# A change to a kernel

A Trainium2 kernel in raw Bass. Each change is traced through the code before it is run; then its result is given, and at the end why.

## The inputs

From the reference program:

~~~python
D_MODEL = 1024
BATCH = 1
SEQ = 512
DEPTH = 2
N_META = 16
CHUNK = 128
EPS = 1e-6
SSD_HEADS = 16
SSD_HEAD_DIM = 64
SSD_INNER = SSD_HEADS * SSD_HEAD_DIM
SSD_GROUPS = 4
SSD_STATE = 128
SSD_CONV = 4
SSD_XBC = SSD_INNER + 2 * SSD_GROUPS * SSD_STATE
RET_HEADS = 4
RET_QK_DIM = 256
RET_V_DIM = 256
RET_QK_WIDTH = RET_HEADS * RET_QK_DIM
RET_WIDTH = RET_HEADS * RET_V_DIM
SB_HEADS = 16
SB_HEAD_DIM = 64
SB_WIDTH = SB_HEADS * SB_HEAD_DIM
LRU_WIDTH = 1024
LRU_BLOCKS = 8
LRU_BLOCK = LRU_WIDTH // LRU_BLOCKS
LRU_CONV = 4
LRU_C = 8.0
FFN_DIM = 2816
FFN_CONV = 3
MIX0_IN = SSD_INNER + SSD_XBC + SSD_HEADS + 2 * RET_QK_WIDTH + 2 * RET_WIDTH
MIX0_OUT = SSD_INNER + RET_WIDTH
MIX1_IN = 3 * SB_WIDTH + 2 * LRU_WIDTH
MIX1_OUT = SB_WIDTH + LRU_WIDTH
kernel_name = 'hybrid_ssd_retention_stickbreak_rglru_block'
~~~

The reference program's inputs, by name, type and shape:

~~~text
x: float32 [1, 512, 1024]
meta_tokens: float32 [16, 1024]
l0_mix_norm: float32 [1024]
l0_w_in: float32 [1024, 7184]
l0_ssd_conv_w: float32 [4, 2048]
l0_ssd_conv_b: float32 [2048]
l0_ssd_dt_bias: float32 [16]
l0_ssd_a_log: float32 [16]
l0_ssd_d: float32 [16]
l0_ssd_norm: float32 [1024]
l0_ret_norm: float32 [1024]
l0_w_out: float32 [2048, 1024]
l0_ffn_norm: float32 [1024]
l0_ffn_w_in: float32 [1024, 5632]
l0_ffn_conv_w: float32 [3, 5632]
l0_ffn_conv_b: float32 [5632]
l0_ffn_w_out: float32 [2816, 1024]
l1_mix_norm: float32 [1024]
l1_w_in: float32 [1024, 5120]
l1_lru_conv_w: float32 [4, 1024]
l1_lru_conv_b: float32 [1024]
l1_lru_wa: float32 [8, 128, 128]
l1_lru_ba: float32 [1024]
l1_lru_wx: float32 [8, 128, 128]
l1_lru_bx: float32 [1024]
l1_lru_lambda: float32 [1024]
l1_w_out: float32 [2048, 1024]
l1_ffn_norm: float32 [1024]
l1_ffn_w_in: float32 [1024, 5632]
l1_ffn_conv_w: float32 [3, 5632]
l1_ffn_conv_b: float32 [5632]
l1_ffn_w_out: float32 [2816, 1024]
final_norm: float32 [1024]
~~~

## The kernel

This version passes the check below. Parts that the changes do not touch are left out, as marked.

~~~python
import concourse.bass as bass
from concourse import mybir
from contextlib import ExitStack
P = 128
D_MODEL, SEQ, N_META = 1024, 512, 16
T = SEQ + N_META
H2 = T // 2
FROM_MIX1, FROM_CONV1, FROM_OUT = 12, 14, N_META
KD = D_MODEL // P
EPS = 1e-6
SSD_HEADS, SSD_GROUPS, HEAD = 16, 4, 64
HPG = SSD_HEADS // SSD_GROUPS
RET_HEADS = 4
# ... lines 14 to 19 left out
NT = 5
SZ = [P, P, P, P, T - 4 * P]
WJ = [T - P * j for j in range(NT)]
OFF = [sum(WJ[:j]) for j in range(NT)]
CAUSAL = sum(WJ)
FULL = OFF[4]
# ... lines 26 to 33 stand in the diff
COLS = {}
_n = 0
# ... lines 36 to 43 left out
NORMS = ("mix0", "ffn0", "mix1", "ffn1", "final")
# ... lines 45 to 56 left out
def wait_count(eng, sem, n):
    if isinstance(n, int) and n <= 0:
        return
    eng.wait_ge(sem, n)
class Chain:
    def __init__(self, eng, sem):
        self.eng, self.sem, self.base, self.n = eng, sem, 0, 0
    def link(self, ins):
        ins.then_inc(self.sem, 1)
        self.n += 1
        self.eng.wait_ge(self.sem, self.base + self.n)
    def enter(self, i, lo, per):
        self.saved, self.per = self.base + self.n, per
        self.base, self.n = self.saved + per * (i - lo), 0
    def leave(self, lo, hi):
        assert self.n == self.per, f"{self.n} links in the loop's body, not {self.per}"
        self.base, self.n = self.saved + self.per * (hi - lo), 0
def build(nc, x_h, vec_h, cst_h, dec_h, w_dt, w_ssd, w_ret, w_out0, w_fi0, w_fo0, w_l1, w_out1, w_fi1, w_fo1,
# ... lines 75 to 78 left out
    with ctx:
        def sb(name, shape, dt=f32, where=ctx):
            return where.enter_context(nc.sbuf_tensor(name, shape, dt))
        def sem(name):
            return ctx.enter_context(nc.semaphore(name))
# ... lines 84 to 88 left out
        wlo = [sb(f"wlo{s}", [P, KH * P], f32r) for s in range(2)]
        vec = sb("vec", [P, NCOL])
# ... lines 91 to 96 stand in the diff
        acc = sb("acc", [P, T])
        rstd = sb("rstd", [P, T])
        eps_col = sb("eps_col", [P, 1])
# ... lines 100 to 102 left out
        idle_g, idle_v, idle_a = (sb(n, [P, 6]) for n in ("idle_g", "idle_v", "idle_a"))
        def scope():
            return ExitStack()
        with scope() as mix:
            yT = sb("yT", [P, 16, T], f32, mix)
# ... lines 108 to 110 left out
            gr = sb("gr", [P, 2, T], f32, mix)
            with scope() as s1:
                xcv = sb("xcv", [P, 4, T], f32, s1)
                zc = sb("zc", [P, 2, T], f32, s1)
                xs = sb("xs", [P, 2, T], f32, s1)
                yb = sb("yb", [P, 2, T], f32, s1)
                dcol = sb("dcol", [P, 2 * SSD_GROUPS], f32, s1)
                x_dt = sb("x_dt", [P, NT, 256], f32, s1)
                cbs = sb("cbs", [P, CAUSAL], f32, s1)
                dec = [sb(f"dec{s}", [P, CAUSAL], f32, s1) for s in range(HPG)]
# ... lines 121 to 124 left out
                csr, one_row = (gr[0:SSD_HEADS, n, :] for n in range(2))
                aexp = sb("aexp", [SSD_HEADS, 1], f32, s1)
            with scope() as s2:
                rq = sb("rq", [P, 2, T], f32, s2)
                rk = sb("rk", [P, 2, T], f32, s2)
# ... lines 130 to 142 stand in the diff
                q_turned, k_turned = (sb(n, [P, T], f32, s3) for n in ("q_turned", "k_turned"))
                vs, gt, xc, tr = vr[:, 0, :], vr[:, 1, :], gr[:, 0, :], gr[:, 1, :]
                ubx = ub[:, 0, :]
                gw = [sb(f"gw{s}", [P, 2 * P], f32, s3) for s in range(2)]
                sv_tok = [sb(f"sv_tok{s}", [P, NT, P], f32, s3) for s in range(2)]
# ... lines 148 to 157 left out
                ge, ti, la = ub[:, 1, 3:3 + T], sq[:, 0, :], sq[:, 1, :]
# ... lines 159 to 169 left out
        sp_ = ctx.enter_context(nc.psum_tensor("small", [P, 4, 512], f32))
        def halves(ap, t0=0):
            return ap[:, t0:T].rearrange("p (h t) -> p h t", h=2)
        def gout(s, t0=0):
# ... lines 174 to 176 left out
        cs_d = nc.dram_tensor("cs_scratch", [SSD_HEADS, T], f32, kind="Internal").ap()
        raw_in = [sem(f"raw_in{s}") for s in range(2)]
        hi_done, lo_done, unit_done = sem("hi_done"), sem("lo_done"), sem("unit_done")
        hn_free = sem("hn_free")
        pair_free = [sem(f"pair_free{s}") for s in range(2)]
        vec_in, const_in = sem("vec_in"), sem("const_in")
# ... lines 183 to 189 stand in the diff
        final_done, out_done = sem("final_done"), sem("out_done")
        fgain_done, fsum_done, froot_done, finv_done, fbc_done = (
            sem(n) for n in ("fgain_done", "fsum_done", "froot_done", "finv_done", "fbc_done"))
        dtx0_done, dtl_done, aexp_done, cs_done, cs_out = (sem(n) for n in ("dtx0_done", "dtl_done", "aexp_done", "cs_done", "cs_out"))
        dtx_done, dtT_done, dtok_done, bc_in = sem("dtx_done"), sem("dtT_done"), sem("dtok_done"), sem("bc_in")
        conv_done, silu_done, txs_done, xdt_done = (
            sem(n) for n in ("conv_done", "silu_done", "txs_done", "xdt_done"))
        cb_done, cbs_done = sem("cb_done"), sem("cbs_done")
        arg_done, e_done, cbm_done, m_done, y_done, yz_done = (
            sem(n) for n in ("arg_done", "e_done", "cbm_done", "m_done", "y_done", "yz_done"))
        ysq_done, ysum_done, ysums_done, yln_done, yrs_done, yout_done = (
# ... lines 201 to 208 stand in the diff
        z_done, l_done, spf_done, suf_done, wb_done, w_done, pv_done = (
            sem(n) for n in ("z_done", "l_done", "spf_done", "suf_done", "wb_done", "w_done", "pv_done"))
        lm_done, tvs_done, svmain_done, svtok_done, ysb_done, gu_done, gth_done, ylru_done = (
            sem(n) for n in ("lm_done", "tvs_done", "svmain_done", "svtok_done", "ysb_done", "gu_done", "gth_done", "ylru_done"))
        sum_done, sphi_done, later_done, lathi_done, latlo_done = (
            sem(n) for n in ("sum_done", "sphi_done", "later_done", "lathi_done", "latlo_done"))
        turned_in = sem("turned_in")
        prep_done, spl_done, spl_ln, zero_done = sem("prep_done"), sem("spl_done"), sem("spl_ln"), sem("zero_done")
        block = ctx.enter_context(nc.Block())
        @block.sync
        def _(sp):
            def unit(w, src, kt=KD):
                wait_count(sp, lo_done, w.v - 1)
                sp.dma_start(raw[w.par][:, 0:kt * P], src).then_inc(raw_in[w.par], 16)
# ... lines 223 to 286 left out
        def _(pe):
# ... lines 288 to 319 left out
            def to_tokens(src, bank0, done):
                for i in range(NT):
                    for c in range(2):
# ... lines 323 to 347 stand in the diff
                if k == 6:
                    pe.wait_ge(const_in, 16)
# ... lines 350 to 360 left out
            def ssd_small(g, step):
                if step == 0:
                    pe.wait_ge(silu_done, g + 1)
                    wait_count(pe, yln_done, g)
# ... lines 365 to 387 stand in the diff
                for h in range(2):
                    ins = pe.matmul(sp_[:, 3 * (1 - h), 0:H2], ones, acc[:, h * H2:(h + 1) * H2], start=True, stop=True)
# ... lines 390 to 395 left out
                    hgemm(At(6, g, W_SSD + c), At(6, g, T_SSD + c), after=ssd_back(g - 2) if later else None)
                    ssd_small(g - 1, c)
# ... lines 398 to 419 stand in the diff
                if c < 5:
                    ssd_small(SSD_GROUPS - 1, c)
# ... lines 422 to 431 left out
            def project(wb, tb, rhs_hi, rhs_lo, kt, ready, per=2, t0=0):
                def tile(i, s, first_pair):
                    for kh in range(per):
                        gemm(At(2 * per, i, wb + per * s + kh), At(2, i, tb + s), rhs_hi, rhs_lo, k0=kh * kt, kt=kt,
                             first=kh == 0, last=kh == per - 1, ready=ready if first_pair and s == 0 else None,
                             t0=t0)
# ... lines 438 to 452 left out
            def scores(n, b, e, behind=None):
                if e == 0:
                    pe.wait_ge(turned_in, 64 * (n + 1))
                for j, q0, w, bk, c0, _ in PIECES:
                    if e == 1 and c0 == 0:
                        pe.wait_ge(wb_done, 3 * n + bk + 1)
                    at = HEAD * (e if bk == 0 else 1 - e)
                    kk, qq = (ks[b], qs[b]) if bk == 0 else (k_turned, q_turned)
                    pe.matmul(sp_[0:SZ[j], bk, c0:c0 + w], kk[at:at + HEAD, P * j:P * j + SZ[j]],
# ... lines 462 to 471 stand in the diff
                    pe.wait_ge(svtok_done, n + 1)
                for k, (bk, c0, w, at) in enumerate(OWN_BANKS):
                    pe.wait_ge(sphi_done, 3 * head + k + 1)
                    pe.matmul(sp_[:, bk, c0:c0 + w], neg_r[:, 0, :], sp_hi[:, at:at + w], start=False, stop=True,
                              skip_group_check=True)
                pe.wait_ge(spf_done, head + 1)
                for bk, c0, w, at in OWN_BANKS:
                    pe.matmul(sp_[:, bk, c0:c0 + w], neg_r[:, 0, :], sp_lo[:, at:at + w], start=False, stop=True,
                              skip_group_check=True)
                pe.wait_ge(lathi_done, 3 * head + 3)
                for bk, c0, w, _, part in LATER_BANKS:
                    pe.matmul(sp_[:, bk, c0:c0 + w], neg_r[:, 1, :], later_hi[part][:, 0:w], start=False, stop=True,
                              skip_group_check=True)
# ... lines 485 to 491 left out
            def values_first(n, b):
                pe.wait_ge(w_done, n + 1)
                for e in range(2):
                    c = head_rows(e)
                    pe.matmul(sp_[c, 1, FIRST], sv_tok[b][:, 0, c], wts[e][:, 0:N_META], start=False, stop=True,
                              skip_group_check=True)
            def values(n, b):
                for j in range(NT):
                    q0 = max(N_META, P * j)
                    for e in range(2):
                        c = head_rows(e)
                        ins = pe.matmul(sp_[c, 3, q0 - N_META:512], sv_tok[b][0:SZ[j], j, c],
                                        wts[e][0:SZ[j], OFF[j] + q0 - P * j:OFF[j] + WJ[j]], start=j == 0,
                                        stop=j == NT - 1, skip_group_check=True)
                ins.then_inc(pv_done, 1)
            def gates(n, b, half_n):
# ... lines 508 to 518 stand in the diff
                for i in range(4):
                    pe.transpose(sp_[:, 3, P * i:P * (i + 1)], vs[:, P * i:P * (i + 1)], ident)
                for e, (bk, c0) in enumerate(V_LAST):
                    ins = pe.matmul(sp_[0:SZ[4], bk, c0:c0 + HEAD], vs[:, 512:T], ident[:, HEAD * e:HEAD * (e + 1)],
# ... lines 523 to 544 left out
            def l1_block(i, b, freed=None):
                for c in range(5):
                    def after(k):
                        l1_small(i, b, c, k)
                    hgemm(At(10, i, W_L1 + 5 * (b + 1) + c), At(10, i, T_L1 + 5 * (b + 1) + c), after=after,
                          t0=l1_from(c), freed=freed if c == 4 else None)
# ... lines 551 to 590 left out
        def _(act):
# ... lines 592 to 643 left out
            def ssd_small(g, step):
# ... lines 645 to 662 left out
                if step == 6:
                    act.wait_ge(ysums_done, g + 1)
                    for h in range(2):
                        ins = act.activation(acc[:, h * H2:(h + 1) * H2], sp_[:, 3 * (1 - h), 0:H2], ACT.Ln,
                                             scale=1.0 / 256, bias=eps_col[:, 0:1])
                    ins.then_inc(yln_done, 1)
                if step == 7:
                    act.wait_ge(yln_done, g + 1)
                    act.activation(acc[:], acc[:], ACT.Exp, scale=-0.5).then_inc(yrs_done, 1)
            def decay(g, h):
# ... lines 673 to 675 left out
                act.activation(e[0:SZ[4], FULL:CAUSAL], e[0:SZ[4], FULL:CAUSAL], ACT.Exp).then_inc(e_done, 1)
# ... lines 677 to 702 left out
            with act.Fori(2, SSD_GROUPS) as g:
                ssd_stage(g)
            def ret_gate(r, c):
                t = At(8, r, T_RET + 6 + c)
# ... lines 707 to 717 stand in the diff
                    ssd_small(SSD_GROUPS - 1, 0)
                if c in back:
# ... lines 720 to 742 left out
            def y_early(L, wb):
                for k, y in enumerate(EARLY[L]):
                    if k < KD - 1:
                        act.wait_ge(hn_free, (KD - 1) * (RET_HEADS - 2 + L) + k + 1)
                    else:
                        act.wait_ge(unit_done, wb)
                    act.activation(hn_hi[:, k, :], yT[:, y, :], ACT.Copy).then_inc(yhi_done, 1)
                split_hi(At(0, 0, wb + 1))
            def y_late(L, wb):
                for k, y in enumerate(LATE[L]):
                    act.activation(y_hi[:, k, :], yT[:, y, :], ACT.Copy).then_inc(yhi_done, 1)
                    if k == 5:
# ... lines 755 to 763 stand in the diff
                        split_hi(At(2, i, wb + s + 2))
                    if per == 2 and (following or not last):
# ... lines 766 to 775 left out
                    else:
                        act.wait_ge(sq_done, KD * n + m + 1)
                        act.activation(hT[:, m, N_META:T], hT[:, m, N_META:T], ACT.Copy,
                                       scale=pcol(NORMS[n], m)).then_inc(fgain_done, 1)
# ... lines 780 to 786 left out
            def ffn_in(wb, tb, L):
                n = slice(FROM_CONV1 * L, T)
                def gate(i):
                    act.wait_ge(cg_done, KF * L + i)
                    act.activation(cg[:, n], cg[:, n], ACT.Silu).then_inc(sg_done, 1)
                def hid(i):
                    act.wait_ge(hidf_done, KF * L + i)
                    act.activation(hid_hi[:, i - 1, n], hidf[:, n], ACT.Copy).then_inc(hhi_done, 1)
# ... lines 795 to 817 left out
            def soft(n, e, between, behind=None):
                act.wait_ge(z_done, 2 * n + e + 1)
# ... lines 820 to 827 left out
                for b, w, at in reversed(BANKS):
                    act.activation(lbuf[:, at:at + w], lbuf[:, at:at + w], ACT.Ln, bias=1.0).then_inc(l_done, 1)
                if behind is not None:
                    behind()
                for k, (b, w, at) in enumerate(reversed(BANKS)):
# ... lines 833 to 835 left out
                    act.activation(sp_hi[:, at:at + w], spb[:, at:at + w], ACT.Copy).then_inc(sphi_done, 1)
                act.wait_ge(later_done, 2 * n + e + 1)
                for _, _, w, at, part in LATER_BANKS:
                    act.activation(later_hi[part][:, 0:w], later[:, at:at + w], ACT.Copy).then_inc(lathi_done, 1)
            def load_exp():
                act.activation(idle_a[:, 0:1], eps_col[:], ACT.Exp)
            def weigh(n, e):
                act.wait_ge(suf_done, 2 * n + e + 1)
                wait_count(act, pv_done, n)
                for b, w, at in BANKS:
                    ins = act.activation(wts[e][:, at:at + w], sp_[:, b, 0:w], ACT.Exp)
                    if e == 0 and b < 2:
                        ins.then_inc(wb_done, 1)
                ins = act.activation(wts[e][0:SZ[4], FULL:CAUSAL], sp_[0:SZ[4], 2, 416:432], ACT.Exp)
                ins.then_inc(wb_done if e == 0 else w_done, 1)
# ... lines 851 to 860 stand in the diff
                act.activation(lt[:], tr, ACT.Tanh, scale=nsp_col(n), bias=nsp_col(n))
                act.activation(la, tr, ACT.Exp, scale=nsp_col(n), bias=nsp_col(n)).then_inc(la_done, 1)
                act.wait_ge(gu_done, n + 1)
                act.activation(ge, ge, ACT.Tanh, scale=GELU_C).then_inc(gth_done, 1)
            def l1_v(n, b):
                act.wait_ge(tvs_done, n + 1)
                wait_count(act, pv_done, n - 1)
                act.activation(sv_tok[b][:, 0:4, :], sp_[:, 3, :].rearrange("p (i c) -> p i c", c=P),
                               ACT.Copy).then_inc(svmain_done, 1)
# ... lines 870 to 876 left out
            def l1_heads_out(n):
                act.wait_ge(pv_done, n + 1)
                act.activation(yT[:, n, N_META:T], sp_[:, 3, :], ACT.Copy).then_inc(ysb_done, 1)
            def hb_col(gate, n):
                return hb[:, gate, bass.ds(n, 1)]
# ... lines 882 to 885 left out
            def lru_root(n):
                act.wait_ge(lb_done, n + 1)
                act.activation(lb[:], lb[:], ACT.Sqrt, scale=0.25).then_inc(root1_done, 1)
# ... lines 889 to 943 left out
            act.activation(frs[:], sp_[:, 0, 0:4], ACT.Sqrt, scale=1.0 / D_MODEL,
                           bias=eps_col[:, 0:1]).then_inc(froot_done, 1)
        @block.vector
        def _(ve):
# ... lines 948 to 958 left out
            def add_squares(n, m, s, first=False):
# ... lines 960 to 963 left out
                else:
                    ve.wait_ge(acc_done, KD * n + m)
                    ve.tensor_tensor(acc[:], acc[:], sq[:, s, :], ALU.add).then_inc(acc_done, 1)
# ... lines 967 to 977 left out
            def conv(dst, src, taps, w0, b0, link, done, t0=0):
                dst = dst[:, t0:T] if t0 else dst
# ... lines 980 to 984 left out
                ins.then_inc(done, 1)
# ... lines 986 to 988 left out
            ve.memset(eps_col[:], EPS).then_inc(prep_done, 1)
# ... lines 990 to 998 left out
                add_squares(0, m, m % 2, first=m == 0)
# ... lines 1000 to 1005 stand in the diff
            ve.wait_ge(unit_done, 1)
            ve.tensor_tensor(halves(dtx), sp_[0:16, 2:4, 0:H2], halves(rstd[0:16, :]),
                             ALU.mult).then_inc(dtx0_done, 1)
            ve.wait_ge(dtx0_done, 1)
            ve.tensor_scalar(dtx, dtx, pcol("ssd_dtb", rows=16), None, ALU.add).then_inc(dtx_done, 1)
# ... lines 1011 to 1017 left out
            def ssd_conv(g, c):
# ... lines 1019 to 1023 left out
                else:
                    wait_count(ve, cb_done, g)
# ... lines 1026 to 1039 left out
            def weigh_pair(g, c):
                for h in (2 * c, 2 * c + 1):
                    ve.wait_ge(e_done, HPG * g + h + 1)
                    ve.wait_ge(cbm_done, g + 1)
                    e = dec[h]
                    ve.tensor_tensor(e[:, 0:FULL], e[:, 0:FULL], cbs[:, 0:FULL], ALU.mult)
                    ve.tensor_tensor(e[0:SZ[4], FULL:CAUSAL], e[0:SZ[4], FULL:CAUSAL], cbs[0:SZ[4], FULL:CAUSAL],
                                     ALU.mult).then_inc(m_done, 1)
# ... lines 1048 to 1057 stand in the diff
                ve.tensor_tensor(acc[:], xs[:, 0, :], xs[:, 1, :], ALU.add).then_inc(ysum_done, 1)
            def norm_out(g):
# ... lines 1060 to 1072 left out
            for c in range(5):
# ... lines 1074 to 1085 left out
                if c == 0:
# ... lines 1087 to 1090 left out
                    ve.tensor_tensor_scan(csr, one_row, dtl, 0.0, ALU.mult, ALU.add).then_inc(cs_done, 1)
                    for e in range(2):
                        rows = slice(HEAD * e, HEAD * (e + 1))
# ... lines 1094 to 1148 left out
            def ret_tile(r, c):
                if c < 2:
                    wait_count(ve, rot_done, 2 * r - 1)
                elif c < 4:
                    wait_count(ve, rot_done, 2 * r)
# ... lines 1154 to 1160 stand in the diff
                ve.wait_ge(pair_free[t.par], t.half + 1)
                wait_count(ve, sc_done, r)
                cos, sin = rope[:, 0, :], rope[:, 1, :]
                ve.tensor_tensor(rt[:], src[:, 1, :], sin, ALU.mult)
                link(ve.tensor_tensor(dst[:, 0, :], src[:, 0, :], cos, ALU.mult))
                link(ve.tensor_tensor(dst[:, 0, :], dst[:, 0, :], rt[:], ALU.subtract))
                ve.tensor_tensor(rt[:], src[:, 1, :], cos, ALU.mult)
# ... lines 1168 to 1205 stand in the diff
                    split_lo(At(8, r, W_RET + c + 1))
                    if c == 0:
                        ret_tile(r - 1, 7)
                        if isinstance(r, int) and r == 1:
                            rotate(0, rq, qr, 1, ch.link)
                            ve.wait_ge(rot_done, 1)
# ... lines 1212 to 1233 stand in the diff
                ve.wait_ge(yhi_done, count + k + 1)
                ve.tensor_tensor(dst_lo[:, k, :], yT[:, y, :], dst_hi[:, k, :].bitcast(f32),
                                 ALU.subtract).then_inc(ylo_done, 1)
# ... lines 1237 to 1247 left out
            def add_tile(w, t, m, t0=0):
                ve.wait_ge(unit_done, w.v + 1)
                ve.tensor_tensor(halves(hT[:, m, :], t0), gout(t.par, t0), halves(hT[:, m, :], t0), ALU.add)\
                  .then_inc(pair_free[t.par], 1)
            y_early(0, lambda: ret_tile(RET_HEADS - 1, 7))
            split_lo(At(0, 0, W_OUT0 + 1))
# ... lines 1254 to 1261 stand in the diff
                        split_lo(At(2, i, wb + s + 2))
                    if per == 2 and (following or not last):
# ... lines 1264 to 1278 left out
            def ffn_in(wb, tb, L):
                t0 = FROM_MIX1 * L
# ... lines 1281 to 1465 left out
            ve.wait_ge(fgain_done, KD)
            for m in range(KD):
# ... lines 1468 to 1474 stand in the diff
            def mask(buf, done):
                for j in range(NT):
                    blk = buf[0:SZ[j], OFF[j]:OFF[j] + SZ[j]]
                    ins = po.affine_select(out=blk, in_=blk, compare_op=ALU.is_ge, fill=0.0, base=0,
                                           pattern=[[1, SZ[j]]], channel_multiplier=-1)
                ins.then_inc(done, 1)
            po.wait_ge(prep_done, 1)
# ... lines 1482 to 1497 stand in the diff
            po.memset(gt[:, 0:FROM_MIX1], 0.0)
            po.memset(ubx[:, 0:3], 0.0)
            for gap in (slice(WJ[1], LATER1), slice(LATER1 + WJ[2], LATER2), slice(LATER2 + WJ[3], LATER3)):
                po.memset(later[:, gap], 0.0)
            po.memset(spb[:, FULL:CAUSAL], 0.0)
            po.memset(sp_lo[:, FULL:CAUSAL].bitcast(f32), 0.0)
            po.memset(sp_hi[:, FULL:CAUSAL].bitcast(f32), 0.0).then_inc(zero_done, 1)
def kernel(**inputs):
# ... lines 1506 to 1521 left out
    def rows(v):
# ... lines 1523 to 1552 left out
    z0, x0, b0, c0 = 0, 1024, 2048, 2560
    dt0, q0 = 3072, 3088
# ... lines 1555 to 1561 left out
        rows = w.reshape(16, P, D_MODEL)
        return np.concatenate([units(rows[list(half)].reshape(-1, D_MODEL), oc, [KD])
                               for half in (EARLY[layer], LATE[layer])])
    gate = np.ascontiguousarray(np.concatenate([a["l1_lru_wa"], a["l1_lru_wx"]], 2))
# ... lines 1566 to 1578 left out
~~~

## The check

Each version is built for the chip and then run in the instruction-level simulator with its race detector on. The run must end, and the outputs must be finite and agree with the reference within bounds. A version can fail by a data race, a semaphore race, a deadlock, NaN or inf, wrong values, a read of memory that it has not written, or a refusal by the build. The simulator fills memory that was never written with NaN and refuses most reads of bytes that still belong to an earlier tile.

## Change 1, to the kernel above

~~~diff
--- before.py
+++ after.py
@@ -26,8 +26,14 @@
 PIECES = [(0, 0, 512, 0, 0, 0), (0, 512, 16, 1, 0, 512), (1, 128, 400, 1, 16, 528),
           (2, 256, 272, 2, 0, 928), (3, 384, 144, 2, 272, 1200), (4, 512, 16, 2, 416, 1344)]
 BANKS = [(0, 512, 0), (1, 416, 512), (2, 416, 928)]
+RET_PIECES = [(0, 0, 288, 0, 0, 0), (0, 288, 240, 1, 0, 288), (1, 128, 400, 2, 0, 528),
+              (2, 256, 272, 1, 240, 928), (3, 384, 144, 0, 288, 1200), (4, 512, 16, 0, 432, 1344)]
+SSD_OUT = (((0, 256, 0), (256, 272, 3)), ((0, 256, 1), (256, 272, 2)))
+RET_OUT = (((0, 256, 0, 0), (256, 272, 1, 0)), ((0, 256, 0, 256), (256, 272, 2, 0)))
+RET_SUMS = ((0, 296, 3, 0), (296, 232, 1, 272))
 V_LAST = ((1, 416), (2, 432))
 FIRST = slice(480, 480 + 16)
+GATE_PIECES = (((0, 280, 0, 0), (280, 248, 1, 0)), ((0, 280, 2, 0), (280, 248, 1, 248)))
 LATER1, LATER2, LATER3, LATER = 528, 928, 1200, 1216
 OWN_BANKS = [(2, 0, 432, 928), (1, 0, 416, 512), (0, 0, 512, 0)]
 LATER_BANKS = [(2, P, 288, LATER2, 2), (1, 0, 416, 384, 1), (0, P, 384, 0, 0)]
@@ -91,6 +97,7 @@
         cst = sb("cst", [P, 5 * P])
         ident_b = sb("ident_b", [P, P], mybir.dt.bfloat16)
         never = sb("never", [P, P], mybir.dt.bfloat16)
+        never2 = sb("never2", [P, 432], mybir.dt.bfloat16)
         neg_r = sb("neg_r", [P, 2, P], f32r)
         ident, ones = cst[:, 0:P], cst[:, P:2 * P]
         sq = sb("sq", [P, 2, T])
@@ -130,13 +137,11 @@
                 rt = sb("rt", [P, T], f32, s2)
                 v_tok = sb("v_tok", [P, NT, 256], f32, s2)
                 sdec = sb("sdec", [P, CAUSAL], f32, s2)
-                o_tok = sb("o_tok", [P, NT, 256], f32, s2)
+                osq = sb("osq", [P, 2, T], f32, s2)
                 rope = sb("rope", [P, 2, T], f32, s2)
                 rdec = sb("rdec", [P, RET_HEADS, T], f32, s2)
                 stats = sb("stats", [P, NT, 6], f32, s2)
                 mv = sb("mv", [P, NT, 2], f32, s2)
-                ret_rs = sb("ret_rs", [P, NT], f32, s2)
-                ret_nh = sb("ret_nh", [P, NT], f32, s2)
             with scope() as s3:
                 qs = [sb(f"qs{s}", [P, T], f32, s3) for s in range(2)]
                 ks = [sb(f"ks{s}", [P, T], f32, s3) for s in range(2)]
@@ -183,7 +188,7 @@
         h_in = [sem(f"h_in{c}") for c in range(KD // 2)]
         sq_done, acc_done, ssq_done, root_done = (sem(n) for n in ("sq_done", "acc_done", "ssq_done", "root_done"))
         rstd_done, nhi_done, nlo_done = sem("rstd_done"), sem("nhi_done"), sem("nlo_done")
-        v_seq, a_seq, g_seq = sem("v_seq"), sem("a_seq"), sem("g_seq")
+        v_seq, a_seq = sem("v_seq"), sem("a_seq")
         yhi_done, ylo_done = sem("yhi_done"), sem("ylo_done")
         cg_done, cu_done, sg_done = sem("cg_done"), sem("cu_done"), sem("sg_done")
         hidf_done, hhi_done, hlo_done = sem("hidf_done"), sem("hhi_done"), sem("hlo_done")
@@ -201,8 +206,9 @@
             sem(n) for n in ("ysq_done", "ysum_done", "ysums_done", "yln_done", "yrs_done", "yout_done"))
         tab_in, rot_done, tv_done, vtok_done, sc_done, sdec_done = (
             sem(n) for n in ("tab_in", "rot_done", "tv_done", "vtok_done", "sc_done", "sdec_done"))
-        o_done, mv_done, rrs_done, on_done, tro_done, yret_done, gs_done = (
-            sem(n) for n in ("o_done", "mv_done", "rrs_done", "on_done", "tro_done", "yret_done", "gs_done"))
+        o_done, osq_done, osum_done, osums_done, oln_done, ors_done, yg_done, yret_done, gs_done = (
+            sem(n) for n in ("o_done", "osq_done", "osum_done", "osums_done", "oln_done", "ors_done", "yg_done",
+                             "yret_done", "gs_done"))
         gw_in = [sem(f"gw_in{s}") for s in range(2)]
         xc_done, gates_done, tri_done, la_done, lb_done, root1_done = (
             sem(n) for n in ("xc_done", "gates_done", "tri_done", "la_done", "lb_done", "root1_done"))
@@ -323,25 +329,11 @@
                         ins = pe.transpose(sp_[0:SZ[i], bank0 + i // 2, (i % 2) * 256 + c * P:(i % 2) * 256 + (c + 1) * P],
                                            src[:, c, P * i:P * i + SZ[i]], ident)
                 ins.then_inc(done, 1)
-            def to_channels(src, done):
-                for i in range(NT):
-                    for c in range(2):
-                        dst = sp_[:, 2 * c, P * i:P * i + P] if i < 4 else sp_[:, 2 * c + 1, 0:SZ[4]]
-                        ins = pe.transpose(dst, src[0:SZ[i], i, c * P:(c + 1) * P], ident[0:SZ[i], 0:SZ[i]])
-                ins.then_inc(done, 1)
-            def causal(keys, queries, done, once=False):
-                for j, q0, n, b, c0, _ in PIECES:
+            def causal(keys, queries, done, pieces):
+                for j, q0, n, b, c0, _ in pieces:
                     for d, (kk, qq) in enumerate(zip(keys, queries)):
                         ins = pe.matmul(sp_[0:SZ[j], b, c0:c0 + n], kk[:, P * j:P * j + SZ[j]], qq[:, q0:q0 + n],
-                                        start=(d == 0) if not once else c0 == 0, stop=d == len(keys) - 1,
-                                        skip_group_check=once)
-                if done is not None:
-                    ins.then_inc(done, 1)
-            def mix_values(wt, val, dst, done):
-                for i in range(NT):
-                    for j in range(i + 1):
-                        at = OFF[j] + P * (i - j)
-                        ins = pe.matmul(dst(i), wt[0:SZ[j], at:at + SZ[i]], val(j), start=j == 0, stop=j == i)
+                                        start=d == 0, stop=d == len(keys) - 1)
                 ins.then_inc(done, 1)
             gemm(At(0, 0, W_DT), At(0, 0, T_DT), hn_hi, hn_lo, ready=(nlo_done, 0), psum=sp_[:, 2:4, :])
             def norm_first(k):
@@ -365,23 +357,21 @@
                     to_tokens(xs, 1, txs_done)
                 if step == 1:
                     pe.wait_ge(xdt_done, g + 1)
-                    causal([xcv[:, 2, :]], [xcv[:, 3, :]], cb_done)
+                    causal([xcv[:, 2, :]], [xcv[:, 3, :]], cb_done, PIECES)
                 if step in (3, 4):
                     ssd_values(g, step - 3)
             def ssd_values(g, c):
                 pe.wait_ge(m_done, HPG * g + 2 * c + 2)
-                for e in range(2):
-                    rows = slice(HEAD * e, HEAD * (e + 1))
-                    pe.matmul(sp_[rows, c, 0:N_META], x_dt[:, 0, P * c + HEAD * e:P * c + HEAD * (e + 1)],
-                              dec[2 * c + e][:, 0:N_META], start=True, stop=True, skip_group_check=True)
                 for j in range(NT):
-                    q0 = max(N_META, P * j)
-                    for e in range(2):
-                        rows = slice(HEAD * e, HEAD * (e + 1))
-                        ins = pe.matmul(sp_[rows, 3 - c, q0 - N_META:512],
-                                        x_dt[0:SZ[j], j, P * c + HEAD * e:P * c + HEAD * (e + 1)],
-                                        dec[2 * c + e][0:SZ[j], OFF[j] + q0 - P * j:OFF[j] + WJ[j]], start=j == 0,
-                                        stop=j == NT - 1, skip_group_check=True)
+                    for q0, n, b in SSD_OUT[c]:
+                        at, skip = max(q0, P * j), max(P * j - q0, 0)
+                        if skip >= n:
+                            continue
+                        for e in range(2):
+                            rows = slice(HEAD * e, HEAD * (e + 1))
+                            ins = pe.matmul(sp_[rows, b, skip:n], x_dt[0:SZ[j], j, P * c + HEAD * e:P * c + HEAD * (e + 1)],
+                                            dec[2 * c + e][0:SZ[j], OFF[j] + at - P * j:OFF[j] + q0 + n - P * j],
+                                            start=j == 0, stop=P * (j + 1) >= min(q0 + n, T), skip_group_check=True)
                 ins.then_inc(y_done, 1)
             def ssd_sums(g):
                 pe.wait_ge(ysum_done, g + 1)
@@ -398,22 +388,34 @@
             ssd_stage(1)
             with pe.Fori(2, SSD_GROUPS) as g:
                 ssd_stage(g)
+            def ret_values(c):
+                for j in range(NT):
+                    for q0, n, b, c0 in RET_OUT[c]:
+                        at, skip = max(q0, P * j), max(P * j - q0, 0)
+                        if skip < n:
+                            ins = pe.matmul(sp_[:, b, c0 + skip:c0 + n], v_tok[0:SZ[j], j, c * P:(c + 1) * P],
+                                            sdec[0:SZ[j], OFF[j] + at - P * j:OFF[j] + q0 + n - P * j], start=j == 0,
+                                            stop=P * (j + 1) >= min(q0 + n, T), skip_group_check=True)
+                return ins
             def ret_small(r, step):
                 if step == 0:
                     wait_count(pe, yret_done, r)
                     pe.wait_ge(pair_free[(T_RET + 5) % 2], (T_RET + 5) // 2 + 1 + 4 * r)
                     to_tokens(vr, 0, tv_done)
-                if step == 1:
+                if step == 2:
                     pe.wait_ge(vtok_done, r + 1)
                     pe.wait_ge(rot_done, 2 * (r + 1))
-                    causal([rk[:, 0, :], rk[:, 1, :]], [rq[:, 0, :], rq[:, 1, :]], sc_done)
-                if step == 3:
+                    causal([rk[:, 0, :], rk[:, 1, :]], [rq[:, 0, :], rq[:, 1, :]], sc_done, RET_PIECES)
+                if step == 4:
                     pe.wait_ge(sdec_done, r + 1)
-                    mix_values(sdec, lambda j: v_tok[0:SZ[j], j, :],
-                               lambda i: sp_[0:SZ[i], i // 2, (i % 2) * 256:(i % 2) * 256 + 256], o_done)
+                    for c in range(2):
+                        ret_values(c).then_inc(o_done, 1)
                 if step == 5:
-                    pe.wait_ge(on_done, r + 1)
-                    to_channels(o_tok, tro_done)
+                    pe.wait_ge(osum_done, r + 1)
+                    for t0, n, b, c0 in RET_SUMS:
+                        ins = pe.matmul(sp_[:, b, c0:c0 + n], ones, acc[:, t0:t0 + n], start=True, stop=True,
+                                        skip_group_check=True)
+                    ins.then_inc(osums_done, 1)
             for c in range(8):
                 hgemm(At(8, 0, W_RET + c), At(8, 0, T_RET + c),
                       after=ssd_back({0: SSD_GROUPS - 2, 6: SSD_GROUPS - 1}[c]) if c in (0, 6) else None)
@@ -462,10 +464,11 @@
                               qq[at:at + HEAD, q0:q0 + w], start=c0 == 0, stop=True, skip_group_check=True)
                 if behind is not None:
                     behind()
-                for j, _, _, bk, c0, _ in (PIECES[0], *PIECES[2:]):
-                    ins = pe.matmul(sp_[0:SZ[j], bk, c0:c0 + SZ[j]], ident_b[0:SZ[j], 0:SZ[j]],
-                                    never[0:SZ[j], 0:SZ[j]], start=False, stop=True, skip_group_check=True)
-                ins.then_inc(z_done, 1)
+                for j, _, _, bk, c0, _ in (PIECES[0], PIECES[2]):
+                    pe.matmul(sp_[:, bk, c0:c0 + P], ident_b[:], never[:], start=False, stop=True,
+                              skip_group_check=True)
+                pe.matmul(sp_[:, 2, 0:432], ident_b[:], never2[:], start=False, stop=True,
+                          skip_group_check=True).then_inc(z_done, 1)
             def suffix(n, e):
                 head = 2 * n + e
                 if e == 0:
@@ -508,11 +511,10 @@
                 wait_count(pe, w_done, n)
                 pe.wait_ge(xc_done, n + 1)
                 pe.wait_ge(gw_in[b], 16 * (half_n + 1))
-                for gate, (b0, b1, c1) in enumerate(((0, 1, 0), (2, 1, 16))):
-                    pe.matmul(sp_[:, b0, 0:512], gw[b][:, gate * P:(gate + 1) * P], xc[:, 0:512],
-                              start=True, stop=True)
-                    ins = pe.matmul(sp_[:, b1, c1:c1 + 16], gw[b][:, gate * P:(gate + 1) * P], xc[:, 512:T],
-                                    start=True, stop=True)
+                for gate, pieces in enumerate(GATE_PIECES):
+                    for t0, w, bk, c0 in pieces:
+                        ins = pe.matmul(sp_[:, bk, c0:c0 + w], gw[b][:, gate * P:(gate + 1) * P], xc[:, t0:t0 + w],
+                                        start=True, stop=True, skip_group_check=True)
                 ins.then_inc(gates_done, 1)
             def v_out(n):
                 wait_count(pe, ysb_done, n - 1)
@@ -707,11 +709,22 @@
                 act.wait_ge(pair_free[t.par], t.half + 1)
                 act.activation(gr[:, c, :], gr[:, c, :], ACT.Silu).then_inc(gs_done, 1)
             def ret_small(r, step):
-                if step == 1:
-                    act.wait_ge(tv_done, r + 1)
-                    wait_count(act, o_done, r)
-                    act.activation(v_tok[:, 0:4, :].rearrange("p (b i) c -> p b (i c)", b=2), sp_[:, 0:2, :], ACT.Copy)
-                    act.activation(v_tok[0:SZ[4], 4, :], sp_[0:SZ[4], 2, 0:256], ACT.Copy).then_inc(vtok_done, 1)
+                if step == 5:
+                    wait_count(act, osum_done, r)
+                    for c in range(2):
+                        act.wait_ge(o_done, 2 * r + c + 1)
+                        for q0, n, b, c0 in RET_OUT[c]:
+                            ins = act.activation(osq[:, c, q0:q0 + n], sp_[:, b, c0:c0 + n], ACT.Square)
+                        ins.then_inc(osq_done, 1)
+                    act.activation(idle_a[:, 2:3], eps_col[:], ACT.Ln)
+                if step == 6:
+                    act.wait_ge(osums_done, r + 1)
+                    for t0, n, b, c0 in RET_SUMS:
+                        ins = act.activation(acc[:, t0:t0 + n], sp_[:, b, c0:c0 + n], ACT.Ln, scale=1.0 / 256,
+                                             bias=eps_col[:, 0:1])
+                    ins.then_inc(oln_done, 1)
+                    act.wait_ge(oln_done, r + 1)
+                    act.activation(acc[:], acc[:], ACT.Exp, scale=-0.5).then_inc(ors_done, 1)
             for c in range(8):
                 back = {0: SSD_GROUPS - 2, 6: SSD_GROUPS - 1}
                 if c == 0:
@@ -755,9 +768,9 @@
                         split_hi(At(0, 0, wb + 1))
             y_early(0, W_OUT0)
             ret_gate(RET_HEADS - 1, 1)
-            ret_small(RET_HEADS - 1, 1)
             for c in range(1, 8):
                 split_hi(At(0, 0, W_OUT0 + c + 1))
+                ret_small(RET_HEADS - 1, c)
             def project(wb, tb, kt, n, per=2, following=True):
                 def tile(i, s, m, last=False):
                     if per == 1 and not last:
@@ -851,10 +864,10 @@
             def l1_gates(n):
                 act.wait_ge(gates_done, n + 1)
                 wait_count(act, lm_done, n)
-                for dst, gate, (b0, b1, c1) in ((tr, 0, (0, 1, 0)), (ti, 1, (2, 1, 16))):
-                    act.activation(dst[:, 0:512], sp_[:, b0, 0:512], ACT.Tanh, scale=0.5, bias=hb_col(gate, n))
-                    ins = act.activation(dst[:, 512:T], sp_[:, b1, c1:c1 + 16], ACT.Tanh, scale=0.5,
-                                         bias=hb_col(gate, n))
+                for gate, dst in enumerate((tr, ti)):
+                    for t0, w, bk, c0 in GATE_PIECES[gate]:
+                        ins = act.activation(dst[:, t0:t0 + w], sp_[:, bk, c0:c0 + w], ACT.Tanh, scale=0.5,
+                                             bias=hb_col(gate, n))
                 ins.then_inc(tri_done, 1)
                 wait_count(act, ylru_done, n)
                 act.wait_ge(tri_done, n + 1)
@@ -1000,6 +1013,10 @@
             ve.wait_ge(const_in, 16)
             ve.tensor_copy(ident_b[:], ident)
             ve.tensor_copy(never[:], cst[:, 4 * P:5 * P])
+            ch.link(ve.memset(never2[:], 0.0))
+            for j, _, _, bk, c0, _ in PIECES:
+                if bk == 2:
+                    ve.tensor_copy(never2[0:SZ[j], c0:c0 + SZ[j]], cst[0:SZ[j], 4 * P:4 * P + SZ[j]])
             ve.tensor_copy(neg_r[:], cst[:, 2 * P:4 * P].rearrange("p (a c) -> p a c", a=2))
             split_lo(At(6, 0, W_SSD + 1))
             invert(0)
@@ -1048,10 +1065,10 @@
             def take(g, c):
                 ve.wait_ge(y_done, 2 * g + c + 1)
                 skip = dcol[:, bass.ds(2 * g + c, 1)]
-                ve.scalar_tensor_tensor(yb[:, c, 0:N_META], xs[:, c, 0:N_META], skip, sp_[:, c, 0:N_META], ALU.mult,
-                                        ALU.add)
-                ch.link(ve.scalar_tensor_tensor(yb[:, c, N_META:T], xs[:, c, N_META:T], skip, sp_[:, 3 - c, :],
-                                                ALU.mult, ALU.add))
+                for q0, n, b in SSD_OUT[c]:
+                    ins = ve.scalar_tensor_tensor(yb[:, c, q0:q0 + n], xs[:, c, q0:q0 + n], skip, sp_[:, b, 0:n], ALU.mult,
+                                                  ALU.add)
+                ch.link(ins)
                 ve.tensor_tensor(yb[:, c, :], yb[:, c, :], zc[:, c, :], ALU.mult).then_inc(yz_done, 1)
             def add_pair(g):
                 ve.wait_ge(ysq_done, 2 * g + 2)
@@ -1154,7 +1171,7 @@
                 elif c < 6:
                     wait_count(ve, tv_done, r)
                 else:
-                    wait_count(ve, yret_done, r)
+                    wait_count(ve, yg_done, r)
                 evacuate(At(8, r, W_RET + c), At(8, r, T_RET + c), halves((qr, kr, vr, gr)[c // 2][:, c % 2, :]))
             def rotate(r, dst, src, last_tile, link):
                 t = At(8, r, T_RET + last_tile)
@@ -1168,38 +1185,44 @@
                 link(ve.tensor_tensor(dst[:, 1, :], src[:, 0, :], sin, ALU.mult))
                 ve.tensor_tensor(dst[:, 1, :], dst[:, 1, :], rt[:], ALU.add).then_inc(rot_done, 1)
             def ret_small(r, step):
-                if step == 2:
+                if step == 1:
+                    ve.wait_ge(tv_done, r + 1)
+                    wait_count(ve, o_done, 2 * r)
+                    v_in = [sp_[0:SZ[i], i // 2, (i % 2) * 256:(i % 2) * 256 + 256] for i in range(NT)]
+                    for i in range(NT):
+                        ins = ve.bn_stats(stats[0:SZ[i], i, :], v_in[i])
+                    ch.link(ins)
+                    ve.tensor_copy(idle_v[:, 0:1], eps_col[:])
+                    for i in range(NT):
+                        ins = ve.bn_aggr(mv[0:SZ[i], i, :], stats[0:SZ[i], i, :])
+                    ch.link(ins)
+                    ve.tensor_copy(idle_v[:, 1:2], eps_col[:])
+                    for i in range(NT):
+                        ins = ve.tensor_scalar(v_tok[0:SZ[i], i, :], v_in[i], mv[0:SZ[i], i, 0:1], None, ALU.subtract)
+                    ins.then_inc(vtok_done, 1)
+                if step == 3:
                     ve.wait_ge(sc_done, r + 1)
-                    wait_count(ve, o_done, r)
-                    for j, q0, n, b, c0, at in PIECES:
+                    for j, q0, n, b, c0, at in RET_PIECES:
                         d0 = q0 - P * j
                         ins = ve.tensor_tensor(sdec[0:SZ[j], at:at + n], sp_[0:SZ[j], b, c0:c0 + n],
                                                rdec[0:SZ[j], r, d0:d0 + n], ALU.mult)
                     ins.then_inc(sdec_done, 1)
-                if step == 4:
-                    ve.wait_ge(o_done, r + 1)
-                    wait_count(ve, tro_done, r)
-                    for i in range(NT):
-                        ins = ve.bn_stats(stats[0:SZ[i], i, :], sp_[0:SZ[i], i // 2, (i % 2) * 256:(i % 2) * 256 + 256])
-                    ch.link(ins)
-                    ve.tensor_copy(idle_v[:, 0:1], eps_col[:])
-                    for i in range(NT):
-                        ins = ve.bn_aggr(mv[0:SZ[i], i, :], stats[0:SZ[i], i, :])
-                    ins.then_inc(mv_done, 1)
-                    ve.wait_ge(rrs_done, r + 1)
-                    for i in range(NT):
-                        ins = ve.tensor_scalar(o_tok[0:SZ[i], i, :], sp_[0:SZ[i], i // 2, (i % 2) * 256:(i % 2) * 256 + 256],
-                                               mv[0:SZ[i], i, 0:1], ret_rs[0:SZ[i], i:i + 1], ALU.subtract, ALU.mult)
-                    ins.then_inc(on_done, 1)
-                if step == 6:
+                if step == 5:
+                    ve.wait_ge(osq_done, 2 * (r + 1))
+                    ve.tensor_tensor(acc[:], osq[:, 0, :], osq[:, 1, :], ALU.add).then_inc(osum_done, 1)
                     ve.wait_ge(gs_done, 2 * (r + 1))
-                    ve.wait_ge(tro_done, r + 1)
                     for c in range(2):
                         gain = pcol("ret_norm", 2 * r + c)
-                        ve.scalar_tensor_tensor(yT[:, 8 + 2 * r + c, 0:512], sp_[:, 2 * c, :], gain, gr[:, c, 0:512],
-                                                ALU.mult, ALU.mult)
-                        ins = ve.scalar_tensor_tensor(yT[:, 8 + 2 * r + c, 512:T], sp_[:, 2 * c + 1, 0:16], gain,
-                                                      gr[:, c, 512:T], ALU.mult, ALU.mult)
+                        for q0, n, b, c0 in RET_OUT[c]:
+                            ins = ve.scalar_tensor_tensor(yT[:, 8 + 2 * r + c, q0:q0 + n], sp_[:, b, c0:c0 + n], gain,
+                                                          gr[:, c, q0:q0 + n], ALU.mult, ALU.mult)
+                    ins.then_inc(yg_done, 1)
+                if step == 7:
+                    ve.wait_ge(ors_done, r + 1)
+                    ve.wait_ge(yg_done, r + 1)
+                    for c in range(2):
+                        y = yT[:, 8 + 2 * r + c, :]
+                        ins = ve.tensor_tensor(y, y, acc[:], ALU.mult)
                     ins.then_inc(yret_done, 1)
             def ret_stage(r):
                 for c in range(8):
@@ -1212,22 +1235,21 @@
                             rotate(0, rk, kr, 3, ch.link)
                     else:
                         ret_tile(r, c - 1)
-                    if c == 2:
+                    ret_small(r - 1, c)
+                    if c == 4:
                         rotate(r, rq, qr, 1, ch.link)
-                    if c == 4:
+                    if c == 6:
                         rotate(r, rk, kr, 3, ch.link)
-                    ret_small(r - 1, c)
             for c in range(8):
                 ssd_slot(SSD_GROUPS - 1, c, At(8, 0, W_RET + c + 1),
                          lambda t: ssd_tile(SSD_GROUPS - 1, 5) if t < 0 else ret_tile(0, t), lambda t: None)
                 if c in (1, 7):
                     norm_out({1: SSD_GROUPS - 2, 7: SSD_GROUPS - 1}[c])
             ve.wait_ge(yout_done, SSD_GROUPS)
-            ve.memset(ret_nh[:], -0.5).then_inc(prep_done, 1)
             ve.wait_ge(tab_in, 32)
             ret_stage(1)
             with ve.Fori(2, RET_HEADS) as r:
-                ch.enter(r, 2, 7)
+                ch.enter(r, 2, 8)
                 ret_stage(r)
             ch.leave(2, RET_HEADS)
             def y_low(dst_hi, dst_lo, k, y, count):
@@ -1254,8 +1276,7 @@
             for c in range(1, 8):
                 split_lo(At(0, 0, W_OUT0 + c + 1))
                 add_tile(At(0, 0, W_OUT0 + c - 1), At(0, 0, T_OUT0 + c - 1), c - 1)
-                if c in (2, 4, 6):
-                    ret_small(RET_HEADS - 1, c)
+                ret_small(RET_HEADS - 1, c)
             def project(wb, tb, kt, n, per=2, following=True, t0=0):
                 def tile(i, s, m, last=False):
                     if per == 1 and not last:
@@ -1468,7 +1489,6 @@
                 ve.tensor_tensor(yT[:, m, N_META:T], hT[:, m, N_META:T], sp_[:, 1, :], ALU.mult).then_inc(final_done, 1)
         @block.gpsimd
         def _(po):
-            ch = Chain(po, g_seq)
             def await_count(sem_, n, k=0):
                 po.wait_ge(sem_, n)
                 po.tensor_tensor(idle_g[:, k:k + 1], eps_col[:], eps_col[:], ALU.mult)
@@ -1482,16 +1502,6 @@
             with po.Fori(0, SSD_GROUPS) as g:
                 await_count(cbs_done, g + 1)
                 mask(cbs, cbm_done)
-            po.wait_ge(prep_done, 2)
-            with po.Fori(0, RET_HEADS) as r:
-                ch.enter(r, 0, 1)
-                await_count(mv_done, r + 1, 5)
-                po.tensor_scalar(ret_rs[:, 0:4], mv[:, 0:4, 1], 1.0, EPS, ALU.mult, ALU.add)
-                ch.link(po.tensor_scalar(ret_rs[0:SZ[4], 4:5], mv[0:SZ[4], 4:5, 1], 1.0, EPS, ALU.mult, ALU.add))
-                po.tensor_tensor(ret_rs[:, 0:4], ret_rs[:, 0:4], ret_nh[:, 0:4], ALU.pow)
-                po.tensor_tensor(ret_rs[0:SZ[4], 4:5], ret_rs[0:SZ[4], 4:5], ret_nh[0:SZ[4], 4:5],
-                                 ALU.pow).then_inc(rrs_done, 1)
-            ch.leave(0, RET_HEADS)
             po.wait_ge(nlo_done, 3 * KD)
             for s in range(2):
                 po.memset(qs[s][:, 0:FROM_MIX1], 0.0)
~~~

### Trace

1. The diff, hunk by hunk.
- Tables: `RET_PIECES`, `SSD_OUT`, `RET_OUT`, `RET_SUMS` and `GATE_PIECES` re-place results in the four `sp_` banks.
- Buffers: `never2` is added, `o_tok` gives way to `osq`, and `ret_rs` and `ret_nh` go.
- Semaphores: `g_seq`, `mv_done`, `rrs_done`, `on_done` and `tro_done` go; `osq_done`, `osum_done`, `osums_done`, `oln_done`, `ors_done` and `yg_done` arrive.
- PE: `causal` takes pieces, `ssd_values` uses `SSD_OUT`, and `ret_values` plus a sums step replace `mix_values` and `to_channels`. `scores` masks bank 2 with one matmul, and `gates` uses `GATE_PIECES`.
- ACT: steps 5 and 6 of `ret_small`, the tail loop, and `l1_gates`.
- DVE: `never2`, `take`, steps 1, 3, 5 and 7 of `ret_small`, rotations moved to c = 4 and 6, and chain size 8.
- GpSimd: the power loop goes.

2. Is the table arithmetic right? `WJ` is 528, 400, 272, 144, 16, so `OFF` is 0, 528, 928, 1200, 1344. `RET_PIECES` fills bank 0 at 0:288, 288:432 and 432:448; bank 1 at 0:240 and 240:512; bank 2 at 0:400. Its last fields 0, 288, 528, 928, 1200, 1344 tile `sdec` without a gap. Both contraction matmuls of a piece run back to back with `start=d == 0`, so a later clear hits only finished sums. This closes.

3. Does `ret_values` accumulate rightly? For the piece (0, 256), j=0 writes 256 columns and j=1 writes 128:256, with stop at 256 ≥ 256. For (256, 272), j=0, 1, 2 write all 272, j=3 writes 128:272 and j=4 writes 256:272 from `sdec[0:16, 1344:1360]`. Channel c=1 starts in bank 0 and clears the written-bits of c=0's columns there, but c=0 has ended and its data stay. Values close.

4. Is the mathematics kept? Step 1 subtracts each value token's mean over 256 channels. The mixing is linear, so the output minus its mean is unchanged. The sum of squares times 1/256 plus EPS, `Ln`, then `Exp` with scale -0.5 gives the inverse root. `yret` multiplies gain, gate and that factor. This closes.

5. Does the DVE chain count match? `rotate` links three times, twice per stage, which is 6. Step 1 links twice, giving 8, and `ch.enter(r, 2, 8)` agrees. `never2` adds one link outside a loop. GpSimd's `prep_done` wait for 2 is removed along with the second increment.

6. Can a stage block? At c=2 PE waits `rot_done` 2(r+1) for the previous head, rotated in the earlier stage at c=4 and 6. `rotate` waits `sc_done` r, given at c=2, before c=4. `o_done` rises by 2 a head, and DVE waits 2r before rewriting `v_tok`. At c=5 the chain is PE `o_done`, ACT `osq_done`, DVE `osum_done`, PE `osums_done`; each producer stands earlier or needs nothing later. The PE and ACT loop calls are left out; nothing printed closes a cycle.

7. Which engines hold bank 0 in step 4? PE runs `for c in range(2): ret_values(c).then_inc(o_done, 1)` with no wait between. `RET_OUT[0]` puts c=0 in bank 0 at 0:256 and `RET_OUT[1]` puts c=1 in bank 0 at 256:512. ACT waits `act.wait_ge(o_done, 2 * r + c + 1)`; for r=0, c=0 that is 1. It then reads `sp_[:, 0, 0:256]` by `Square`. PE at that time is issuing c=1: j=0 into bank 0 at 256:512, j=0 into bank 2, then j=1 into bank 0 at 384:512. Nothing orders that Square with those writes. All four quadrants are used by both. The columns differ, but the Trainium skill's PSUM page says two engines on one bank and quadrant collide even at disjoint columns, with no arbitration. This is a conflict.

8. Is bank 1 any better in step 5? PE waits only `osum_done` r+1, then `RET_SUMS` writes bank 1 at 272:504. DVE raises `osum_done` and next reads `sp_[:, 1, 0:272]` for `yT`, after `gs_done`, with only `yg_done` behind it. PE waits on no `yg_done`. ACT in step 6 also waits only `osums_done` before its `Ln` of bank 1, so it too may meet DVE there. These are further unordered pairs on one bank.

9. Does the rest of the code keep banks apart? `SSD_OUT` gives c=0 banks 0 and 3 and c=1 banks 1 and 2, so `take(g, 0)` beside `ssd_values(g, 1)` shares none. `ssd_sums` uses 0 and 3 only after `ysum_done`. `scores` for e=1 waits `wb_done` bank by bank. Only the new retention step shares.

10. Is `acc` safe? DVE writes it in step 5, PE reads it before `osums_done`, ACT writes after that, and DVE reads after `ors_done`. `osq` is rewritten after `osum_done` r. Both close.

11. Is `never2` whole? Bank 2's pieces lie at 0, 272 and 416; the memset covers 432 columns and copies fill 0:128, 272:400 and 416:432 for 16 rows. The full-height mask matmul also touches rows 16 and up of 416:432. `OWN_BANKS` already adds to those rows over 432 columns, and ACT reads that stretch as `sp_[0:SZ[4], 2, 416:432]`. This closes.

12. Do the gates overwrite anything? Bank 1 is now used to 496, across `V_LAST` at 416 and `FIRST` at 480:496. The lines that read those and that order the calls are left out, so this stays undecided. Within `gates` itself, ACT waits `gates_done`, so its reads follow all four matmuls.

13. New operands: DVE's `scalar_tensor_tensor` takes one PSUM tensor and one SBUF tensor, and `tensor_scalar` one PSUM tensor. Both fit the rule of one PSUM input. `osq` needs 4224 bytes against 5120 for `o_tok`, and `never2` adds 864, so space does not grow.

14. Weighing: the first fault met is ACT's Square of bank 0 against PE's c=1 writes in head 0. No semaphore separates them and the timing makes them overlap. The bank 1 sums against DVE's read come next. Values and counts otherwise hold. The forecast is a data race in the form of a PSUM bank conflict; the remaining doubt is whether the detector works by bank or only by bytes, as the bytes are disjoint.

Verdict before the run: it fails with a data race (chance of passing: 36 in 100).

### Result

The version failed with a data race.

~~~text
PsumBankConflict: PSUM bank conflict (core 0): Activation READ(small) and the earlier PE WRITE(small) both use PSUM bank 4, partitions 0-31, and nothing orders them: the earlier instruction is PE instruction #2052 and engine Activation is only synchronized with PE instructions through #2049.
Prior Instruction I-2449 :  PE Matmult out=[dt.float32@small_set+384:[[2048, 128], [1, 128]]] in=[dt.float32@sdec_set+528:[[1360, 128], [1, 128]], dt.float32@v_tok_set+384:[[1280, 128], [1, 128]]] start_tensor_calc=False stop_tensor_calc=True tile_size=(128, 128) tile_position=(0, 0) 
Current Instruction I-8573 : ACT Activation wait:S[o_done]>=1 out=[dt.float32@osq_set:[[1056, 128], [1, 256]]] in=[dt.float32@small_set:[[2048, 128], [1, 256]], 0, 1, 0] func=ActivationFunctionType.Square 
~~~

## Trying a fix

Step 7 found this: I-8573, ACT's Square under `o_done`>=1, reads bank 4 (`sp_` bank 0), while I-2449 is PE's c=1, j=1 write at 384. Waiting for `2 * (r + 1)` orders both channels. Step 8's bank 1 overlap needs the sums to wait for `yg_done`.

~~~diff
--- before.py
+++ after.py
@@ -413,4 +413,5 @@
                 if step == 5:
                     pe.wait_ge(osum_done, r + 1)
+                    pe.wait_ge(yg_done, r + 1)
                     for t0, n, b, c0 in RET_SUMS:
                         ins = pe.matmul(sp_[:, b, c0:c0 + n], ones, acc[:, t0:t0 + n], start=True, stop=True,
@@ -713,5 +714,5 @@
                     wait_count(act, osum_done, r)
                     for c in range(2):
-                        act.wait_ge(o_done, 2 * r + c + 1)
+                        act.wait_ge(o_done, 2 * (r + 1))
                         for q0, n, b, c0 in RET_OUT[c]:
                             ins = act.activation(osq[:, c, q0:q0 + n], sp_[:, b, c0:c0 + n], ACT.Square)
~~~

ACT reads only after both channels, and DVE's bank 1 reads end before the sums and the `Ln` behind them. DVE needs only `osq_done` and `gs_done` before `yg_done`, neither resting on the sums, so no cycle is seen. No count or space changes. The remaining risk is a hidden fault, chiefly `GATE_PIECES` reaching 496 across `V_LAST` and `FIRST`, whose ordering lines are left out. A pass is more likely than not. Chance of passing: 77 in 100.

The patched version passed the check.

The pass confirms that the reported bank 0 pair is ordered and that the added waits close no cycle. It cures the fault; the patched version was not run on a chip. Neither wait was tested alone. ACT gives up squaring c=0 beside PE's c=1 matmuls, its bank 1 piece included. The bank 3 sum also waits, though DVE does not read that bank. Taking c=1's first piece out of bank 0 instead needs 256 columns elsewhere: c=1's second piece leaves 240 in bank 2 and c=0 holds 272 columns of bank 1, while `RET_SUMS` takes 296 of bank 3 only in step 5, now behind `yg_done`.

## Why change 1 failed

The deciding rule stands in the Trainium skill's PSUM page: two engines may not use one bank and quadrant unordered, even at disjoint columns.

Before the change `mix_values` raised `o_done` once, after both channel halves, and DVE waited `r + 1` before reading any of them.

By that page a chip that overlaps the pair raises `PSUM_COLLISION` and mostly returns wrong reads.

The trace in hindsight. Step 7 decided it, naming the bank, the wait value and the j=1 write.

Step 6 is false for head 0: "rotated in the earlier stage at c=4 and 6". Head 0 is rotated inside stage 1: `rotate(0, rq, qr, 1, ch.link)` stands under c == 0 with r == 1. The finding is untouched.

Step 14's "the timing makes them overlap" is a guess; the message shows only missing order. Its doubt is settled: the check works by bank.

Step 8's bank 1 pairs were not reported, but the code supports them. The patched version orders them by PE's wait for `yg_done` before the sums.

Step 13's "space does not grow" holds only while `s2` is open. `never2` lies in the outer scope and `osq` in `s2`, so 864 bytes a partition are added while `s1` or `s3` is open. The run was not refused for space.

Steps 6 and 12 leaned on left-out lines, and so did the try's "no cycle is seen", since the PE and ACT loop calls are left out. The patched version passed with `GATE_PIECES` as the change has it.

To carry over. When a change lets one engine read the first half of a result while PE still computes the second, list the PSUM bank and the 32-partition quadrants of every matmul after the increment; where both engines use one bank and quadrant, different columns do not separate them.
